# A change to a kernel

A Trainium2 kernel in raw Bass. Each change is traced through the code before it is run; then its result is given, and at the end why.

## The inputs

From the reference program:

~~~python
D_MODEL = 1024
BATCH = 1
SEQ = 512
DEPTH = 1
CHUNK = 64
Q_BLOCK = 128
SB_WIDTH = D_MODEL // 2
SB_HEAD_DIM = 64
SB_HEADS = SB_WIDTH // SB_HEAD_DIM
ML_WIDTH = D_MODEL - SB_WIDTH
ML_HEADS = 4
ML_HEAD_DIM = ML_WIDTH // ML_HEADS
MIX_WIDTH = SB_WIDTH + ML_WIDTH
CONV_WIDTH = 4
IN_SIZES = (SB_WIDTH, SB_WIDTH, SB_WIDTH, 2 * ML_WIDTH, ML_WIDTH, ML_WIDTH, ML_HEADS, ML_HEADS)
IN_WIDTH = 3 * SB_WIDTH + 4 * ML_WIDTH + 2 * ML_HEADS
PEER_HEADS = 8
PEER_NKEYS = 128
PEER_EXPERTS = PEER_NKEYS * PEER_NKEYS
PEER_TOPK = 16
PEER_QDIM = 256
PEER_HALF = PEER_QDIM // 2
PEER_TOKEN_BLOCK = 128
N_MOD = 6
EPS = 1e-6
DEPTH_2 = 2
N_META = 16
EPS_2 = 1e-5
N_A_LAYERS = DEPTH_2 // 2
N_B_LAYERS = DEPTH_2 - N_A_LAYERS
DIFF_HEAD_DIM = 64
DIFF_HEADS = D_MODEL // (2 * DIFF_HEAD_DIM)
DIFF_V_DIM = 2 * DIFF_HEAD_DIM
ROPE_THETA = 500000.0
ROT_DIM = DIFF_HEAD_DIM // 4
MLA_HEADS = D_MODEL // 64
MLA_NOPE = 64
MLA_ROPE = 32
MLA_V = 64
Q_LORA = 3 * D_MODEL // 8
CONV_W = 3
def setup_inputs(seed=0):
    out = dict(first_inputs(seed))
    for name, value in second_inputs(seed + 1).items():
        if name != "x":
            out[name + "_2"] = value
    return out
def setup_inputs(seed=0):
    import zlib
    import numpy as np
    out = dict(_drawn_inputs(seed))
    spreads = {}
    factors = {'g_norm1': 3.521,
     'b_igate': 64.0,
     'g_q_sb': 5.896,
     'g_k_sb': 5.667,
     'g_out_sb': 3.327,
     'g_out_ml': 4.29,
     'a_lambda_q1_2': 8.0,
     'a_sub_norm_2': 3.963,
     'kv_norm_2': 8.0,
     'kv_a_norm_2': 8.0,
     'b_attn_norm_2': 8.0,
     'b_q_a_norm_2': 8.0,
     'ffn_norm_2': 3.373,
     'ffn_conv_b_2': 8.0,
     'final_norm_2': 8.071}
    for name, (base, spread) in spreads.items():
        noise = np.random.default_rng([zlib.crc32(name.encode()), seed]).standard_normal(out[name].shape)
        drawn = base * np.exp(spread * noise) if base else spread * noise
        out[name] = __import__('jax').numpy.asarray(drawn.astype(out[name].dtype))
    for name, factor in factors.items():
        out[name] = (out[name] * factor).astype(out[name].dtype)
    return out
~~~

## The kernel

This version passes the check below. Parts that the changes do not touch are left out, as marked.

~~~python
from contextlib import ExitStack
import math
import numpy as np
import concourse.bass as bass
from concourse import mybir
F32 = mybir.dt.float32
F32R = mybir.dt.float32r
U32 = mybir.dt.uint32
ALU = mybir.AluOpType
ACT = mybir.ActivationFunctionType
AX = mybir.AxisListType.X
P = 128
D = 1024
DC = D // P
SEQ = 512
META = 16
L = META + SEQ
HALF = L // 2
TB = SEQ // P
BANK = 512
SB_HEADS, SB_DIM = 8, 64
ML_HEADS, ML_DIM = 4, 128
CONV1 = 4
# ... lines 24 to 26 left out
DIFF_HEADS, DIFF_DIM, DIFF_V = 8, 64, 128
MLA_HEADS, NOPE, ROPE, MLA_V = 16, 64, 32, 64
QK_MLA = NOPE + ROPE
Q_LORA, KV_LORA = 384, 256
QC, KVC = Q_LORA // P, KV_LORA // P
D_FF = 2816
FC = D_FF // P
# ... lines 34 to 39 left out
SLOT = 1024
RING = 4
# ... lines 42 to 45 left out
TURN = {}
_t = 0
for _n, _k in STAGES:
    TURN[_n] = _t
# ... lines 50 to 57 left out
RUNS = []
# ... lines 59 to 84 left out
TILES = 64
# ... lines 86 to 92 left out
    squares = 0
    groups = 0
    def __init__(self, groups, tokens):
        self.chunks = groups
        self.T = tokens
        self.q0, self.g0 = Norm.squares, Norm.groups
        Norm.squares += sum(len(g) for g in groups)
        Norm.groups += len(groups)
        self.done = Norm.groups
class Split:
    chunks = 0
# ... lines 104 to 106 left out
        self.q0, self.r0 = Split.chunks, Split.raws
        Split.chunks += DC
        Split.raws += DC - 1 if norm else 0
def build(nc, c_d, ada_d, stream, consts_d, vecs_d, tables_d, x_d, meta_d, keys_d, act_d, gates_d, out_d):
    with ExitStack() as ctx:
        def sem(name):
            return ctx.enter_context(nc.semaphore(name))
# ... lines 114 to 127 left out
        h_hi = place("h_hi", [P, DC, L], F32R)
        h_lo = place("h_lo", [P, DC, L], F32R)
        h32 = place("h32", [P, 2 * DC, L], at=at_h)
# ... lines 131 to 140 left out
        ps = ctx.enter_context(nc.psum_tensor("ps", [P, 8, BANK], F32))
        def view(at, *dims, dt=F32, rows=P, of=None):
            n = int(np.prod(dims))
            of = of if of is not None else arena_r if dt == F32R else arena
            assert at + n <= of.shape[1], (at, dims, of.shape)
            a = of[0:rows, at:at + n]
            if dt == U32:
                a = a.bitcast(dt)
            if len(dims) == 2:
                a = a.rearrange("p (a b) -> p a b", b=dims[1])
            if len(dims) == 3:
                a = a.rearrange("p (a b c) -> p a b c", b=dims[1], c=dims[2])
            if len(dims) == 4:
                a = a.rearrange("p (a b c d) -> p a b c d", b=dims[1], c=dims[2], d=dims[3])
            return a
        def cst(name, n=P, rows=P):
            return const[0:rows, CONST[name]:CONST[name] + n]
        def col(name, i=0, rows=P):
            return vec[0:rows, VEC[name] + i:VEC[name] + i + 1]
        ident, ones, ones64 = cst("ident"), cst("ones"), cst("ones64")
        xf = x[:, :, META:L]
        h_tmp = view(4448, 2, L)
        sq1 = view(0, 2, SEQ)
        rstd1 = view(1024, 2, SEQ)
        ada_w = view(5504, 2 * DC, D)
        ada_late = view(10328, 2, RING, D)
        silu_c = view(22632, D)
        qk = view(2112, 8, SEQ)
        conv_in = view(6208, 8, SEQ + CONV1 - 1)
        v_sb = view(10328, TB, SEQ)
        v_ml = view(12376, TB, SEQ)
# ... lines 172 to 176 left out
        e_row = view(21592, SEQ, rows=4)
# ... lines 178 to 188 stand in the diff
        gate_t = view(3136, SEQ)
# ... lines 190 to 215 left out
        sq2 = view(0, 2, L)
        rstd2 = view(1056, 2, L)
# ... lines 218 to 236 left out
        gated_hi = view(2208, FC, L, dt=F32R)
        gated_lo = view(2208 + FC * L, FC, L, dt=F32R)
# ... lines 239 to 257 left out
        y_out = h32[:, 0:DC, :]
# ... lines 259 to 265 left out
        vec_in, const_in, x_in = sem("vec_in"), sem("const_in"), sem("x_in")
        later_in = sem("later_in")
        ada_in = [sem(f"ada_in{k}") for k in range(4)]
# ... lines 269 to 272 left out
        slot_used = sem("slot_used")
# ... lines 274 to 277 left out
        h_split = sem("h_split")
        sq_ready = sem("sq_ready")
        sq_summed = sem("sq_summed")
        ln_done = sem("ln_done")
        rstd_ready = sem("rstd_ready")
        normed = sem("normed")
# ... lines 284 to 287 left out
        gates_taken = sem("gates_taken")
        win_taken = sem("win_taken")
# ... lines 290 to 305 left out
        conv_step = sem("conv_step")
        conv_silu = sem("conv_silu")
# ... lines 308 to 319 left out
        out_added = sem("out_added")
        q_peer_taken = sem("q_peer_taken")
# ... lines 322 to 339 left out
        y_added = sem("y_added")
        raw_taken = sem("raw_taken")
# ... lines 342 to 367 left out
        ffn_added = [sem(f"ffn_added{k}") for k in range(2)]
        o_added = [sem(f"o_added{k}") for k in range(2)]
# ... lines 370 to 379 left out
        head_made = sem("head_made")
# ... lines 381 to 386 stand in the diff
        n_in1 = Norm([every], SEQ)
        n_qk = Norm([[c] for c in range(8)], SEQ)
        n_ysb = Norm([[c] for c in range(4)], SEQ)
        n_yml = Norm([[c] for c in range(4)], SEQ)
        n_in2 = Norm([every], SEQ)
        n_diff = Norm([every], L)
        n_sub = Norm([[c] for c in range(8)], L)
        n_ffn0 = Norm([every], L)
        n_lat = Norm([every], L)
        n_ckv = Norm([[0, 1]], L)
        n_cq = Norm([[0, 1, 2]], L)
        n_ffn1 = Norm([every], L)
        n_fin = Norm([every], L)
        Split.chunks = Split.raws = 0
        s_in1 = Split(n_in1)
        s_mix = Split()
        s_in2 = Split(n_in2)
        s_diff = Split(n_diff)
        s_od = Split()
        s_ffn0 = Split(n_ffn0)
        s_om = Split()
        s_ffn1 = Split(n_ffn1)
        def pieces(T):
            return [(0, T)] if T <= BANK else [(0, HALF), (HALF, T)]
        def ms_psum(gi, T):
            return ps[:, 4 + gi % 2, 0:T] if T <= BANK else ps[:, 4 + 2 * (gi % 2):6 + 2 * (gi % 2), 0:HALF]
        def split(ap):
            return ap.rearrange("p (a b) -> p a b", b=HALF)
        def wait(eng, s, value):
            if not isinstance(value, int) or value > 0:
                eng.wait_ge(s, value)
        def turns(eng, n, body):
            body(0)
            if n == 2:
                body(1)
            elif n > 2:
                with eng.Fori(1, n) as i:
# ... lines 424 to 473 stand in the diff
                for c in group:
                    last = dve.scalar_tensor_tensor(dst(c), src(c), gain(c), r, ALU.mult, ALU.mult)
                last.then_inc(normed, 1)
        def split_normed(dve, sp, src, gain, shift=None):
            n, first = sp.norm, L - sp.norm.T
            gi = n.g0
# ... lines 480 to 489 left out
        def low_part(dve, sp, c, src, first, shift=None):
# ... lines 491 to 496 left out
        def high_normed(act, sp, c, shift=None):
# ... lines 498 to 511 left out
        def split_wait(pe, name, turn, s):
            pe.wait_ge(lo_ready, turn * RING + (s + 1 - UNSPLIT[name]))
# ... lines 514 to 517 left out
        def split_next(act, name, turn, s):
            split_slot(act, turn + (TURN[name] + 1), s)
# ... lines 520 to 534 left out
        def used(turn, s):
            return turn * RING + (s + 1)
# ... lines 537 to 542 stand in the diff
                with sp.Fori(first + 1, min(end + 1, TURNS)) as i:
                    for s in range(RING):
                        if plain:
                            sp.wait_ge(slot_used, i * RING + (s + 1 - RING))
# ... lines 547 to 551 left out
        def _(pe):
            def three(h, w):
# ... lines 554 to 574 stand in the diff
                    part = (h_hi, h_lo)[p][:, c, META:L].bitcast(F32)
                    last = pe.matmul(ps[0:36, 4, :], vec[:, o:o + 36], part,
# ... lines 577 to 579 left out
            for name, n in (("qk_sb", 2), ("v_sb", 1), ("qk_ml", 2), ("v_ml", 1), ("o_ml", 1)):
                if name.startswith("v"):
                    pe.wait_ge(win_taken, tile)
                    for s in range(RING):
# ... lines 584 to 592 left out
                        last.then_inc(slot_used, 1)
                    tile += TB
# ... lines 595 to 605 stand in the diff
                o = (0, 512, 1024, 896)[s]
                return ps[:, bank0 + o // BANK, o % BANK:o % BANK + SEQ - s * P]
# ... lines 608 to 664 left out
                last.then_inc(mb_ready, 1)
# ... lines 666 to 672 stand in the diff
            ml_scores(0)
            for h in range(ML_HEADS):
                if h + 1 < ML_HEADS:
# ... lines 676 to 681 left out
                for bank, lhs in ((6, None), (7, ones)):
                    for s in range(TB):
                        o = (0, 512, 1024, 896)[s]
                        lhsT = v_ml[:, s, h * P:(h + 1) * P] if lhs is None else lhs
                        last = pe.matmul(ps[:, bank, s * P:SEQ], lhsT, w_buf[:, h % 2, o:o + SEQ - s * P],
                                         start=s == 0, stop=s == TB - 1)
                last.then_inc(num_ready, 1)
# ... lines 689 to 704 stand in the diff
# ... lines 705 to 769 left out
# ... lines 770 to 786 stand in the diff
                        o = at0 + c * step
                        last = pe.matmul(ps[0:M, 2 * pair + b, 0:HALF], slot(s)[:, o:o + M], src[:, c, lo:hi],
                                         start=c == 0, stop=c == chunks - 1)
                return last
            def rot(src, pair, rows=P, name="swap_d"):
                for b, (lo, hi) in enumerate(pieces(L)):
# ... lines 793 to 807 stand in the diff
                        rot(raw_d[:, (s + 1) % 2, :], 2 + (s + 1) % 2).then_inc(rot_ready, 1)
            turns(pe, 4, qk_tiles)
            pe.wait_ge(raw_taken, 16)
# ... lines 811 to 884 left out
            for u in range(n + 3):
# ... lines 886 to 889 left out
# ... lines 890 to 933 stand in the diff
                slot_wait(pe, turn + k // RING, k % RING)
# ... lines 935 to 1018 left out
            for u in range(n + 3):
# ... lines 1020 to 1023 left out
# ... lines 1024 to 1042 stand in the diff
            exp_log(act)
            act.wait_ge(x_in, 16)
# ... lines 1045 to 1054 left out
            for name, n in (("qk_sb", 8), ("v_sb", 4), ("qk_ml", 8), ("v_ml", 4), ("o_ml", 4)):
                if name == "qk_ml":
                    act.wait_ge(pads_zeroed, 5)
                    act.wait_ge(row_min, 2)
# ... lines 1059 to 1064 stand in the diff
                        continue
                    if name == "qk_sb":
# ... lines 1067 to 1070 left out
                    src = ps[:, t % 4, :]
                    if name == "o_ml":
                        act.activation(sig_o[:, t, :], src, ACT.Sigmoid).then_inc(win_taken, 1)
                    else:
# ... lines 1075 to 1087 stand in the diff
                act.activation(z_buf[:, h % 2, :], ps[:, 0:3, :].rearrange("p a b -> p (a b)")[:, 0:1280], ACT.Copy,
                               scale=SB_DIM ** -0.5).then_inc(z_copied, 1)
# ... lines 1090 to 1099 left out
            sb_copy(1)
# ... lines 1101 to 1107 stand in the diff
                if h + 2 < SB_HEADS:
                    sb_copy(h + 2)
                if h == SB_HEADS - 1:
# ... lines 1111 to 1120 stand in the diff
                act.wait_ge(mb_ready, h + 1)
# ... lines 1122 to 1137 left out
                high_mixed(c)
# ... lines 1139 to 1148 stand in the diff
                for s in range(RING):
                    act.wait_ge(slot_used, used(TURN["peer_q"] + i, s))
                    act.activation(at(q_peer, RING * i + s), ps[:, s, :], ACT.Copy).then_inc(q_peer_taken, 1)
# ... lines 1152 to 1241 left out
            for j in range(2):
# ... lines 1243 to 1253 stand in the diff
                return ps[0:rows, 2 * k:2 * k + 2, 0:HALF]
# ... lines 1255 to 1306 left out
            def high_head(c):
                act.wait_ge(normed, n_sub.g0 + c + 1)
                act.activation(h_hi[:, c, :], o_d[:, c, :], ACT.Copy).then_inc(h_hi_ready, 1)
# ... lines 1310 to 1319 stand in the diff
                def up(i):
                    name = f"ffn_in{k}"
                    for e in range(2):
                        act.wait_ge(slot_used, used(i + TURN[name], 2 * e))
                        wait(act, fconv_step[k], i * 6 + (3 * e - 3))
                        act.activation(split(a_pad[:, e, CONV2 - 1:]), pair(2 * e), ACT.Copy).then_inc(a_taken[k], 1)
                        split_next(act, name, i, 2 * e)
                        act.wait_ge(fconv_step[k], i * 6 + (3 * e + 3))
                        act.activation(u_ffn[:, e, :], u_ffn[:, e, :], ACT.Silu).then_inc(fsilu_done[k], 1)
                        split_next(act, name, i, 2 * e + 1)
# ... lines 1330 to 1342 stand in the diff
            for k in range(6):
                act.wait_ge(slot_used, used(t0, k))
                dst = ckv[:, k, :] if k < 2 else kr_raw[0:QK_MLA, :] if k == 2 else cq[:, k - 3, :]
# ... lines 1346 to 1398 left out
            for s in range(RING):
                split_slot(act, TURN["o_mla"], s)
# ... lines 1401 to 1414 stand in the diff
                first, end, unsplit, _ = RUNS[run]
# ... lines 1416 to 1426 left out
        def _(dve):
# ... lines 1428 to 1471 left out
            for k in range(LOG_SEQ):
                dve.wait_ge(row_step, k + 2)
                src, dst = f_pad[k % 2], f_pad[(k + 1) % 2]
                dve.tensor_tensor(dst[:, SEQ:], src[:, SEQ:], src[:, SEQ - (1 << k):2 * SEQ - (1 << k)], ALU.add)\
# ... lines 1476 to 1483 stand in the diff
                dve.tensor_tensor(w_buf[:, h % 2, :], ps[:, 3:6, :].rearrange("p a b -> p (a b)")[:, 0:1280],
                                  z_buf[:, h % 2, :], ALU.add).then_inc(logw_ready, 1)
# ... lines 1486 to 1502 stand in the diff
                wait(dve, between_ready, h - 1)
                dve.scalar_tensor_tensor(sp_buf[:, h % 2, :], z, -1.0, z, ALU.mult, ALU.min).then_inc(nabs_ready, 1)
            def sb_softplus(h):
                z, sp = z_buf[:, h % 2, :], sp_buf[:, h % 2, :]
# ... lines 1507 to 1510 left out
            for h in range(SB_HEADS):
                if h + 1 < SB_HEADS:
# ... lines 1513 to 1526 stand in the diff
                        dve.wait_ge(max_step, k + 1)
                        src, dst = m_pad[k % 2], m_pad[(k + 1) % 2]
# ... lines 1529 to 1724 left out
            def pair(k, rows=P):
                return ps[0:rows, 2 * k:2 * k + 2, 0:HALF]
# ... lines 1727 to 1812 left out
            def ffn(k, n, sp):
                split_normed(dve, sp, lambda c: x[:, c, :], lambda c: col("ffn_norm", DC * k + c))
                dve.memset(a_pad[:, :, 0:CONV2 - 1], 0.0).then_inc(ffn_zero, 1)
                def up(i):
                    for e in range(2):
                        f = i * 2 + e
                        s0 = i * 6 + 3 * e
                        u = u_ffn[:, e, :]
                        def column(name, width, j, f=f):
                            o = VEC[name] + FC * width * k + j
                            if isinstance(f, int):
                                return vec[:, o + width * f:o + width * f + 1]
                            return vec[:, bass.ds(f * width + o, 1)]
                        dve.wait_ge(a_taken[k], f + 1)
                        wait(dve, gated_split[k], i * 2 + (e - 1))
                        dve.tensor_scalar(u, a_pad[:, e, 0:L], column("ffn_conv_w", CONV2, 0), column("ffn_conv_b", 1, 0),
                                          ALU.mult, ALU.add).then_inc(fconv_step[k], 1)
                        for j in range(1, CONV2):
                            dve.wait_ge(fconv_step[k], s0 + j)
                            dve.scalar_tensor_tensor(u, a_pad[:, e, j:j + L], column("ffn_conv_w", CONV2, j), u,
                                                     ALU.mult, ALU.add).then_inc(fconv_step[k], 1)
                        dve.wait_ge(fsilu_done[k], f + 1)
                        dve.wait_ge(slot_used, used(i + TURN[f"ffn_in{k}"], 2 * e + 1))
                        dve.tensor_tensor(split(u), split(u), pair(2 * e + 1), ALU.mult).then_inc(ffn_gated[k], 1)
                        dve.wait_ge(gated_hi_done[k], f + 1)
                        dve.tensor_tensor(at(gated_lo, f), u, at(gated_hi, f), ALU.subtract).then_inc(gated_split[k], 1)
# ... lines 1839 to 1845 stand in the diff
            dve.wait_ge(rstd_ready, n_lat.done)
            r = rstd2[:, n_lat.g0 % 2, :]
# ... lines 1848 to 1880 left out
            for u in range(n + 1):
# ... lines 1882 to 1889 left out
                if u:
# ... lines 1891 to 1895 left out
                    dve.tensor_scalar(p, p, sm_rec[:, v % 4:v % 4 + 1], None, ALU.mult).then_inc(m_scaled, 1)
            for c in range(DC):
# ... lines 1898 to 1904 stand in the diff
# ... lines 1905 to 1928 left out
        down = np.zeros((DC, P, 3 * SLOT), f32)
# ... lines 1930 to 1961 left out
    put("g_q_sb", np.tile(a["g_q_sb"][0], 2)[:, None])
    put("g_k_sb", np.tile(a["g_k_sb"][0], 2)[:, None])
# ... lines 1964 to 1990 left out
        half = rot_dim // 2
# ... lines 1992 to 2024 left out
~~~

## The check

Each version is built for the chip and then run in the instruction-level simulator with its race detector on. The run must end, and the outputs must be finite and agree with the reference within bounds. A version can fail by a data race, a semaphore race, a deadlock, NaN or inf, wrong values, a read of memory that it has not written, or a refusal by the build. The simulator fills memory that was never written with NaN and refuses most reads of bytes that still belong to an earlier tile.

## Change 1, to the kernel above

~~~diff
--- before.py
+++ after.py
@@ -178,11 +178,11 @@
         n_row = view(22104, SEQ, rows=4)
         u_col = view(22616, TB, ML_HEADS)
         den = view(2112, 2, SEQ)
-        floor = view(23656, ML_HEADS, SEQ)
+        floor = view(3136, ML_HEADS, SEQ)
         z_buf = view(0, 2, 1280, of=work_w)
         sp_buf = view(2560, 2, 1280, of=work_w)
         w_buf = view(5120, 2, 1280, of=work_w)
-        conv = h32[:, 0:DC, 0:SEQ]
+        conv = [view(23656, SEQ)] + [conv_in[:, c, 0:SEQ] for c in range(DC - 1)]
         mixed = h32[:, DC:2 * DC, META:L]
         idx1 = view(2112, SEQ)
         idx2 = view(2624, SEQ)
@@ -381,6 +381,7 @@
         m_made, m_max, m_nmax, m_prob = sem("m_made"), sem("m_max"), sem("m_nmax"), sem("m_prob")
         m_rec, m_scaled, m_turned = sem("m_rec"), sem("m_scaled"), sem("m_turned")
         m_kept, m_av, m_taken = sem("m_kept"), sem("m_av"), sem("m_taken")
+        out_normed = sem("out_normed")
         stored = sem("stored")
         every = list(range(DC))
         Norm.squares = Norm.groups = 0
@@ -424,50 +425,54 @@
                     body(i)
         def at(t, k):
             return t[:, k, :] if isinstance(k, int) else t[:, bass.ds(k, 1), :].rearrange("p o n -> p (o n)")
-        def norm_sums(pe, n, lhsT):
-            k = n.q0
+        def norm_sums(pe, n, lhsT, only=None):
+            k = 0
             for g, group in enumerate(n.chunks):
                 gi = n.g0 + g
-                wait(pe, ln_done, gi - 1)
                 dst = ms_psum(gi, n.T)
                 for j, _ in enumerate(group):
-                    pe.wait_ge(sq_ready, k + 1)
-                    src = (sq1 if n.T == SEQ else sq2)[:, k % 2, :]
-                    for b, (lo, hi) in enumerate(pieces(n.T)):
-                        last = pe.matmul(dst if n.T == SEQ else dst[:, b, :], lhsT, src[:, lo:hi],
-                                         start=j == 0, stop=j == len(group) - 1)
-                    last.then_inc(sq_summed, 1)
+                    if only is None or k in only:
+                        if j == 0:
+                            wait(pe, ln_done, gi - 1)
+                        pe.wait_ge(sq_ready, n.q0 + k + 1)
+                        src = (sq1 if n.T == SEQ else sq2)[:, (n.q0 + k) % 2, :]
+                        for b, (lo, hi) in enumerate(pieces(n.T)):
+                            last = pe.matmul(dst if n.T == SEQ else dst[:, b, :], lhsT, src[:, lo:hi],
+                                             start=j == 0, stop=j == len(group) - 1)
+                        last.then_inc(sq_summed, 1)
                     k += 1
+        def norm_square(act, n, src, k, ready=None):
+            c = [c for group in n.chunks for c in group][k]
+            wait(act, sq_summed, n.q0 + k - 1)
+            if ready is not None:
+                ready(c)
+            act.activation((sq1 if n.T == SEQ else sq2)[:, (n.q0 + k) % 2, :], src(c), ACT.Square).then_inc(sq_ready, 1)
+        def norm_root(act, n, g, scale, eps):
+            gi = n.g0 + g
+            act.wait_ge(sq_summed, n.q0 + sum(len(group) for group in n.chunks[:g + 1]))
+            wait(act, normed, gi - 1)
+            r = (rstd1 if n.T == SEQ else rstd2)[:, gi % 2, :]
+            act.activation(r if n.T == SEQ else split(r), ms_psum(gi, n.T), ACT.Ln,
+                           bias=col("eps", eps), scale=scale).then_inc(ln_done, 1)
+            act.wait_ge(ln_done, gi + 1)
+            act.activation(r, r, ACT.Exp, scale=-0.5).then_inc(rstd_ready, 1)
         def norm_rstd(act, n, src, scale, eps, ready=None, behind=None):
-            at_q = [n.q0]
-            def squares(g):
-                for c in n.chunks[g]:
-                    k = at_q[0]
-                    wait(act, sq_summed, k - 1)
-                    if ready is not None:
-                        ready(c)
-                    act.activation((sq1 if n.T == SEQ else sq2)[:, k % 2, :], src(c), ACT.Square).then_inc(sq_ready, 1)
-                    at_q[0] += 1
-            squares(0)
-            summed = n.q0
-            for g, group in enumerate(n.chunks):
-                gi = n.g0 + g
-                if g + 1 < len(n.chunks):
-                    squares(g + 1)
-                summed += len(group)
-                act.wait_ge(sq_summed, summed)
-                wait(act, normed, gi - 1)
-                r = (rstd1 if n.T == SEQ else rstd2)[:, gi % 2, :]
-                act.activation(r if n.T == SEQ else split(r), ms_psum(gi, n.T), ACT.Ln,
-                               bias=col("eps", eps), scale=scale).then_inc(ln_done, 1)
-                act.wait_ge(ln_done, gi + 1)
-                act.activation(r, r, ACT.Exp, scale=-0.5).then_inc(rstd_ready, 1)
-                if behind is not None:
-                    behind(g)
+            k = 0
+            for g in range(len(n.chunks) + 1):
+                if g < len(n.chunks):
+                    for _ in n.chunks[g]:
+                        norm_square(act, n, src, k, ready)
+                        k += 1
+                if g:
+                    norm_root(act, n, g - 1, scale, eps)
+                    if behind is not None:
+                        behind(g - 1)
         def exp_log(act):
             act.preload_act_table_set("natural_log_exp_and_others")
-        def norm_apply(dve, n, src, gain, dst):
+        def norm_apply(dve, n, src, gain, dst, only=None):
             for g, group in enumerate(n.chunks):
+                if only not in (None, g):
+                    continue
                 gi = n.g0 + g
                 dve.wait_ge(rstd_ready, gi + 1)
                 r = (rstd1 if n.T == SEQ else rstd2)[:, gi % 2, :]
@@ -537,6 +542,7 @@
         block = ctx.enter_context(nc.Block())
         @block.sync
         def _(sp):
+            sp.wait_ge(x_in, 16)
             for s in range(RING):
                 sp.dma_start(ring[:, s, :], stream[s]).then_inc(slot_loaded[s], 16)
             for first, end, unsplit, plain in RUNS:
@@ -554,21 +560,31 @@
                 return (w[0], h[0]), (w[0], h[1]), (w[1], h[0])
             def weights(s, lo, hi):
                 return w_hi[:, s, lo:hi], w_lo[:, s, lo:hi]
-            def tile1(name, turn, s, bank, sp=None, between=None):
+            def part1(s, c, bank):
+                h = h_hi[:, c, META:L], h_lo[:, c, META:L]
+                for p, (w, v) in enumerate(three(h, weights(s, c * P, (c + 1) * P))):
+                    last = pe.matmul(ps[:, bank, :], w, v, start=c == 0 and p == 0, stop=c == DC - 1 and p == 2)
+                return last
+            def tile1(name, turn, s, bank, between=None):
                 split_wait(pe, name, turn, s)
                 for c in range(DC):
-                    if sp is not None:
-                        pe.wait_ge(h_split, sp.q0 + c + 1)
-                    h = h_hi[:, c, META:L], h_lo[:, c, META:L]
-                    for p, (w, v) in enumerate(three(h, weights(s, c * P, (c + 1) * P))):
-                        last = pe.matmul(ps[:, bank, :], w, v, start=c == 0 and p == 0, stop=c == DC - 1 and p == 2)
+                    last = part1(s, c, bank)
                     if c == DC - 1:
                         last.then_inc(slot_used, 1)
                     if between is not None and c % 2:
                         between(c // 2)
+            def first_tiles(name, sp, part):
+                for s in range(2):
+                    split_wait(pe, name, TURN[name], s)
+                for c in range(DC):
+                    pe.wait_ge(h_split, sp.q0 + c + 1)
+                    for s in range(2):
+                        last = part(s, c, s)
+                        if c == DC - 1:
+                            last.then_inc(slot_used, 1)
             pe.wait_ge(const_in, 16)
             norm_sums(pe, n_in1, ones)
-            pe.wait_ge(h_split, s_in1.q0 + DC)
+            first_tiles("qk_sb", s_in1, part1)
             for c in range(DC):
                 o = VEC["w_gates"] + 36 * c
                 for p in range(2):
@@ -595,11 +611,16 @@
                 else:
                     for i in range(n):
                         for s in range(RING):
-                            wait(pe, win_taken, tile - 3)
-                            tile1(name, TURN[name] + i, s, s)
+                            if tile >= 2:
+                                wait(pe, win_taken, tile - 3)
+                                tile1(name, TURN[name] + i, s, s)
                             tile += 1
-            pe.wait_ge(gates_taken, 2)
-            norm_sums(pe, n_qk, ones64)
+                            if name == "qk_ml" and s + i == 0:
+                                pe.wait_ge(gates_taken, 2)
+                            if name == "qk_ml" and RING * i + s:
+                                norm_sums(pe, n_qk, ones64, [RING * i + s - 1])
+                if name == "v_ml":
+                    norm_sums(pe, n_qk, ones64, [7])
             pe.wait_ge(normed, n_qk.done)
             pe.wait_ge(win_taken, 28)
             def causal(bank0, s):
@@ -666,7 +687,7 @@
             def ml_scores(h):
                 wait(pe, wqk_ready, h)
                 for s in range(TB):
-                    last = pe.matmul(causal(0, s), conv[:, 4 + h, s * P:(s + 1) * P], conv[:, h, s * P:SEQ],
+                    last = pe.matmul(causal(0, s), conv[4 + h][:, s * P:(s + 1) * P], conv[h][:, s * P:SEQ],
                                      start=True, stop=True)
                 last.then_inc(mqk_ready, 1)
             ml_decay(0)
@@ -689,16 +710,19 @@
             norm_sums(pe, n_yml, ones)
             pe.wait_ge(wqk_ready, ML_HEADS)
             pe.wait_ge(dec_ready, 4 * ML_HEADS)
-            for t in range(DC):
+            first_tiles("w_out", s_mix, part1)
+            for t in range(2, DC):
                 wait(pe, out_added, t - 3)
-                tile1("w_out", TURN["w_out"] + t // 4, t % 4, t % 4, s_mix if t == 0 else None)
-            norm_sums(pe, n_in2, ones)
+                tile1("w_out", TURN["w_out"] + t // 4, t % 4, t % 4)
+                norm_sums(pe, n_in2, ones, [t - 2])
+            norm_sums(pe, n_in2, ones, [6, 7])
             pe.wait_ge(out_added, DC)
             def q_tiles(i):
-                for s in range(RING):
-                    t = RING * i + s
-                    wait(pe, q_peer_taken, t - 3)
-                    tile1("peer_q", TURN["peer_q"] + i, s, s, s_in2 if isinstance(i, int) and i == 0 and s == 0 else None)
+                if isinstance(i, int):
+                    first_tiles("peer_q", s_in2, part1)
+                for s in range(2 if isinstance(i, int) else 0, RING):
+                    wait(pe, q_peer_taken, i * RING + (s - 3))
+                    tile1("peer_q", TURN["peer_q"] + i, s, s)
             turns(pe, 4, q_tiles)
             pe.wait_ge(q_peer_taken, QH)
             pe.wait_ge(later_in, 32)
@@ -770,17 +794,18 @@
             pe.wait_ge(act_split, last_step * 4 + 4)
             share(t0 + 47, ((0, 0), (0, 1)), (early_hi, early_lo), last_step * 16)
             share(t0 + 47, ((0, 2), (0, 3)), late_parts(last_step % 2), last_step * 16 + DC)
-            def tile2(name, turn, s, pair, sp=None):
+            def part2(s, c, pair):
+                h = h_hi[:, c, :], h_lo[:, c, :]
+                for p, (w, v) in enumerate(three(h, weights(s, c * P, (c + 1) * P))):
+                    for b, (lo, hi) in enumerate(pieces(L)):
+                        last = pe.matmul(ps[:, 2 * pair + b, 0:HALF], w, v[:, lo:hi], start=c == 0 and p == 0,
+                                         stop=c == DC - 1 and p == 2)
+                return last
+            def tile2(name, turn, s, pair):
                 split_wait(pe, name, turn, s)
                 for c in range(DC):
-                    if sp is not None:
-                        pe.wait_ge(h_split, sp.q0 + c + 1)
-                    h = h_hi[:, c, :], h_lo[:, c, :]
-                    for p, (w, v) in enumerate(three(h, weights(s, c * P, (c + 1) * P))):
-                        for b, (lo, hi) in enumerate(pieces(L)):
-                            last = pe.matmul(ps[:, 2 * pair + b, 0:HALF], w, v[:, lo:hi], start=c == 0 and p == 0,
-                                             stop=c == DC - 1 and p == 2)
-                return last
+                    last = part2(s, c, pair)
+                last.then_inc(slot_used, 1)
             def tile2_plain(s, src, pair, chunks=DC, at0=0, step=P, M=P):
                 for c in range(chunks):
                     for b, (lo, hi) in enumerate(pieces(L)):
@@ -793,15 +818,16 @@
                     last = pe.matmul(ps[0:rows, 2 * pair + b, 0:HALF], tab(name, rows, rows), src[0:rows, lo:hi],
                                      start=True, stop=True)
                 return last
-            pe.wait_ge(y_added, TILES * DC)
             norm_sums(pe, n_diff, ones)
             pe.wait_ge(tables_in, 16)
             def qk_tiles(i):
+                if isinstance(i, int):
+                    first_tiles("qk_diff", s_diff, part2)
                 for s in range(RING):
                     t = RING * i + s
-                    wait(pe, raw_taken, t + -1)
-                    tile2("qk_diff", TURN["qk_diff"] + i, s, s % 2,
-                          s_diff if isinstance(i, int) and i == 0 and s == 0 else None).then_inc(slot_used, 1)
+                    if s >= 2 or not isinstance(i, int):
+                        wait(pe, raw_taken, t + -1)
+                        tile2("qk_diff", TURN["qk_diff"] + i, s, s % 2)
                     if s or not isinstance(i, int) or i:
                         pe.wait_ge(raw_taken, t)
                         wait(pe, rope_step, t * 3 + -6)
@@ -890,44 +916,45 @@
                 if u >= 3:
                     d_out(u - 3)
             norm_sums(pe, n_sub, ones)
-            def out_tiles(name, k, sp):
-                for t in range(DC):
+            def out_tiles(name, k, sp, n):
+                first_tiles(name, sp, part2)
+                for t in range(2, DC):
                     wait(pe, o_added[k], t - 1)
-                    tile2(name, TURN[name] + t // 4, t % 4, t % 2, sp if t == 0 else None).then_inc(slot_used, 1)
-            out_tiles("o_diff", 0, s_od)
-            def ffn(k, n, sp):
-                norm_sums(pe, n, ones)
+                    tile2(name, TURN[name] + t // 4, t % 4, t % 2)
+                    norm_sums(pe, n, ones, [t - 2])
+                norm_sums(pe, n, ones, [6, 7])
+            out_tiles("o_diff", 0, s_od, n_ffn0)
+            def ffn(k, sp, after):
                 def up(i):
                     name = f"ffn_in{k}"
                     for e in range(2):
+                        if isinstance(i, int) and e == 0:
+                            first_tiles(name, sp, part2)
+                            continue
                         wait(pe, a_taken[k], i * 2 + (e - 1))
-                        tile2(name, i + TURN[name], 2 * e, 2 * e, sp if isinstance(i, int) and i == 0 and e == 0 else None)\
-                            .then_inc(slot_used, 1)
+                        tile2(name, i + TURN[name], 2 * e, 2 * e)
                         wait(pe, ffn_gated[k], i * 2 + (e - 1))
-                        tile2(name, i + TURN[name], 2 * e + 1, 2 * e + 1).then_inc(slot_used, 1)
+                        tile2(name, i + TURN[name], 2 * e + 1, 2 * e + 1)
                 turns(pe, FC // 2, up)
                 pe.wait_ge(gated_split[k], FC)
-                def down(i):
-                    for t in range(4):
-                        wait(pe, ffn_added[k], i * 4 + (t - 3))
-                        for q in range(3):
-                            s = 3 * t + q
-                            split_wait(pe, f"ffn_out{k}", i * 3 + (TURN[f"ffn_out{k}"] + s // RING), s % RING)
-                            for c in range(8):
-                                f = 8 * q + c
-                                if f >= FC:
-                                    continue
-                                g = gated_hi[:, f, :], gated_lo[:, f, :]
-                                for p, (w, v) in enumerate(three(g, weights(s % RING, c * P, (c + 1) * P))):
-                                    for b, (lo, hi) in enumerate(pieces(L)):
-                                        last = pe.matmul(ps[:, 2 * t + b, 0:HALF], w, v[:, lo:hi],
-                                                         start=f == 0 and p == 0, stop=f == FC - 1 and p == 2)
-                            last.then_inc(slot_used, 1)
-                turns(pe, 2, down)
+                for t in range(DC):
+                    wait(pe, ffn_added[k], t - 1)
+                    for q in range(3):
+                        s = 3 * t + q
+                        split_wait(pe, f"ffn_out{k}", TURN[f"ffn_out{k}"] + s // RING, s % RING)
+                        for c in range(8 * q, min(8 * q + 8, FC)):
+                            g = gated_hi[:, c, :], gated_lo[:, c, :]
+                            for p, (w, v) in enumerate(three(g, weights(s % RING, c % 8 * P, (c % 8 + 1) * P))):
+                                for b, (lo, hi) in enumerate(pieces(L)):
+                                    last = pe.matmul(ps[:, 2 * (t % 2) + b, 0:HALF], w, v[:, lo:hi],
+                                                     start=c == 0 and p == 0, stop=c == FC - 1 and p == 2)
+                        last.then_inc(slot_used, 1)
+                    if t >= 2:
+                        norm_sums(pe, after, ones, [t - 2])
+                norm_sums(pe, after, ones, [6, 7])
             pe.wait_ge(o_added[0], DC)
-            ffn(0, n_ffn0, s_ffn0)
+            ffn(0, s_ffn0, n_lat)
             pe.wait_ge(ffn_added[0], DC)
-            norm_sums(pe, n_lat, ones)
             pe.wait_ge(normed, n_lat.done)
             turn = TURN["mla"]
             def mla_slot(k):
@@ -1024,19 +1051,21 @@
                 if u >= 3:
                     m_out(u - 3)
             pe.wait_ge(m_taken, MLA_HEADS)
-            out_tiles("o_mla", 1, s_om)
+            out_tiles("o_mla", 1, s_om, n_ffn1)
             pe.wait_ge(o_added[1], DC)
-            ffn(1, n_ffn1, s_ffn1)
-            pe.wait_ge(ffn_added[1], DC)
-            norm_sums(pe, n_fin, ones)
+            ffn(1, s_ffn1, n_fin)
         @block.scalar
         def _(act):
+            def fetch_modulation(k):
+                act.dma_start(ada_w[:, 4 * k:4 * k + 4, :], ada_d[:, 4 * k:4 * k + 4, :]).then_inc(ada_in[k], 16)
             act.dma_start(silu_c, c_d).then_inc(vec_in, 16)
             act.dma_start(vec[:, :], vecs_d).then_inc(vec_in, 16)
+            fetch_modulation(0)
+            fetch_modulation(1)
             act.dma_start(x[:, :, META:L], x_d).then_inc(x_in, 16)
             act.dma_start(const[:, :], consts_d).then_inc(const_in, 16)
-            for k in range(4):
-                act.dma_start(ada_w[:, 4 * k:4 * k + 4, :], ada_d[:, 4 * k:4 * k + 4, :]).then_inc(ada_in[k], 16)
+            fetch_modulation(2)
+            fetch_modulation(3)
             act.dma_start(x[:, :, 0:META], meta_d).then_inc(later_in, 16)
             act.wait_ge(vec_in, 32)
             act.activation(silu_c, silu_c, ACT.Silu).then_inc(silu_c_ready, 1)
@@ -1059,6 +1088,10 @@
                     act.activation(e_row, e_row, ACT.Exp).then_inc(row_act, 1)
                     act.wait_ge(row_act, 1)
                     act.activation(e_row, e_row, ACT.Ln, bias=1.0).then_inc(row_act, 1)
+                if name == "o_ml":
+                    for c in range(DC):
+                        act.wait_ge(conv_step, CONV1 * (c + 1))
+                        act.activation(conv[c], conv[c], ACT.Silu).then_inc(conv_silu, 1)
                 for t in range(n):
                     if name.startswith("v"):
                         split_next(act, name, 0, t)
@@ -1075,13 +1108,17 @@
                         dst = qk[:, t, :] if name == "qk_sb" else conv_in[:, t, CONV1 - 1:]
                         act.activation(dst, src, ACT.Copy).then_inc(win_taken, 1)
                         split_next(act, name, t // 4, t % 4)
+                    if name == "qk_ml":
+                        if t:
+                            norm_root(act, n_qk, t - 1, 1.0 / SB_DIM, 0)
+                        norm_square(act, n_qk, lambda c: qk[:, c, :], t, lambda c: act.wait_ge(win_taken, 8))
                 if name == "v_sb":
                     act.wait_ge(ada_done, 12)
+                if name == "v_ml":
+                    norm_root(act, n_qk, 7, 1.0 / SB_DIM, 0)
                 for b in range(TB if name.startswith("v") else 0):
                     act.activation((v_sb if name == "v_sb" else v_ml)[:, b, :], ps[:, b, :], ACT.Copy).then_inc(win_taken, 1)
-            act.wait_ge(win_taken, 8)
             exp_log(act)
-            norm_rstd(act, n_qk, lambda c: qk[:, c, :], 1.0 / SB_DIM, 0)
             def sb_copy(h):
                 act.wait_ge(z_ready, h + 1)
                 wait(act, logw_ready, h - 1)
@@ -1101,7 +1138,7 @@
             for h in range(SB_HEADS):
                 if h + 1 < SB_HEADS:
                     sb_log(h + 1)
-                if h == 5:
+                if h == 3:
                     act.wait_ge(max_step, MAX_STEPS)
                     act.activation(e_row, e_row, ACT.Exp, scale=-1.0).then_inc(row_act, 1)
                 sb_weights(h)
@@ -1111,10 +1148,6 @@
                     for k in range(ML_HEADS):
                         act.wait_ge(floor_made, k + 1)
                         act.activation(floor[:, k, :], ps[:, 7, :], ACT.Copy).then_inc(floor_ready, 1)
-            for c in range(8):
-                act.wait_ge(conv_step, 4 * (c + 1))
-                act.activation(conv[:, c, :], conv[:, c, :], ACT.Silu).then_inc(conv_silu, 1)
-            exp_log(act)
             norm_rstd(act, n_ysb, lambda c: mixed[:, c, :], 1.0 / SB_DIM, 0, lambda c: act.wait_ge(y_taken, c + 1))
             act.wait_ge(u_col_ready, 1)
             for h in range(ML_HEADS):
@@ -1139,10 +1172,15 @@
             norm_rstd(act, n_yml, lambda c: mixed[:, 4 + c, :], 1.0 / ML_DIM, 0, lambda c: act.wait_ge(ml_out, c + 1),
                       lambda g: gated_chunk(g - 1) if g else None)
             gated_chunk(3)
-            for t in range(DC):
-                split_next(act, "w_out", t // 4, t % 4)
+            def split_and_square(name, n, src, ready):
+                for t in range(DC):
+                    split_next(act, name, t // 4, t % 4)
+                    if t:
+                        norm_square(act, n, src, t - 1, ready)
+                norm_square(act, n, src, DC - 1, ready)
+            split_and_square("w_out", n_in2, lambda c: xf[:, c, :], lambda c: act.wait_ge(out_added, c + 1))
             act.dma_start(keys, keys_d).then_inc(later_in, 16)
-            norm_rstd(act, n_in2, lambda c: xf[:, c, :], 1.0 / D, 0, lambda c: act.wait_ge(out_added, c + 1))
+            norm_root(act, n_in2, 0, 1.0 / D, 0)
             for c in range(DC):
                 high_normed(act, s_in2, c, lambda c: mod[:, 3 * DC + c:3 * DC + c + 1])
             def q_copy(i):
@@ -1243,11 +1281,11 @@
                 high_gated(last_step * 4 + 2 + j, early_hi[:, j, :], early[:, last_step % 2, j, :])
             for s in range(RING):
                 split_next(act, "experts", 47, s)
-            act.wait_ge(y_added, TILES * DC)
             act.dma_start(table, tables_d).then_inc(tables_in, 16)
             exp_log(act)
             act.wait_ge(later_in, 32)
-            norm_rstd(act, n_diff, lambda c: x[:, c, :], 1.0 / D, 1)
+            norm_rstd(act, n_diff, lambda c: x[:, c, :], 1.0 / D, 1,
+                      lambda c: act.wait_ge(y_added, (TILES - 1) * DC + c + 1))
             for c in range(DC):
                 high_normed(act, s_diff, c)
             def pair(k, rows=P):
@@ -1310,10 +1348,9 @@
             norm_rstd(act, n_sub, lambda c: o_d[:, c, :], 1.0 / DIFF_V, 1, lambda c: act.wait_ge(o_taken, c + 1),
                       lambda g: high_head(g - 1) if g else None)
             high_head(7)
-            for t in range(DC):
-                split_next(act, "o_diff", t // 4, t % 4)
-            def ffn(k, n, sp, ready):
-                norm_rstd(act, n, lambda c: x[:, c, :], 1.0 / D, 1, ready)
+            split_and_square("o_diff", n_ffn0, lambda c: x[:, c, :], lambda c: act.wait_ge(o_added[0], c + 1))
+            def ffn(k, n, sp, after):
+                norm_root(act, n, 0, 1.0 / D, 1)
                 for c in range(DC):
                     high_normed(act, sp, c)
                 act.wait_ge(ffn_zero, k + 1)
@@ -1330,13 +1367,17 @@
                         act.wait_ge(ffn_gated[k], i * 2 + (e + 1))
                         act.activation(at(gated_hi, i * 2 + e), u_ffn[:, e, :], ACT.Copy).then_inc(gated_hi_done[k], 1)
                 turns(act, FC // 2, up)
-                def down(i):
-                    for s in range(RING):
-                        split_next(act, f"ffn_out{k}", i, s)
-                turns(act, 5, down)
-            ffn(0, n_ffn0, s_ffn0, lambda c: act.wait_ge(o_added[0], c + 1))
-            exp_log(act)
-            norm_rstd(act, n_lat, lambda c: x[:, c, :], 1.0 / D, 1, lambda c: act.wait_ge(ffn_added[0], c + 1))
+                def square(t):
+                    norm_square(act, after, lambda c: x[:, c, :], t, lambda c: act.wait_ge(ffn_added[k], c + 1))
+                for s in range(3 * DC):
+                    if s < 3 * DC - RING:
+                        split_next(act, f"ffn_out{k}", s // RING, s % RING)
+                    if s % 3 == 2 and s > 3:
+                        square(s // 3 - 1)
+                square(DC - 1)
+                exp_log(act)
+            ffn(0, n_ffn0, s_ffn0, n_lat)
+            norm_root(act, n_lat, 0, 1.0 / D, 1)
             act.wait_ge(ffn_added[0], DC)
             act.dma_start(table, tables_d).then_inc(tables_in, 16)
             t0 = TURN["mla"]
@@ -1401,14 +1442,14 @@
                 act.wait_ge(m_taken, 4 * s + 4)
                 for c in (2 * s, 2 * s + 1):
                     act.activation(h_hi[:, c, :], o_m[:, c, :], ACT.Copy).then_inc(h_hi_ready, 1)
-            for t in range(DC):
-                split_next(act, "o_mla", t // 4, t % 4)
-            ffn(1, n_ffn1, s_ffn1, lambda c: act.wait_ge(o_added[1], c + 1))
-            exp_log(act)
-            norm_rstd(act, n_fin, lambda c: x[:, c, :], 1.0 / D, 1, lambda c: act.wait_ge(ffn_added[1], c + 1))
-            act.wait_ge(normed, n_fin.done)
-            act.dma_start(out_d, y_out[:, :, META:L]).then_inc(stored, 16)
-            act.wait_ge(stored, 16)
+            split_and_square("o_mla", n_ffn1, lambda c: x[:, c, :], lambda c: act.wait_ge(o_added[1], c + 1))
+            ffn(1, n_ffn1, s_ffn1, n_fin)
+            norm_root(act, n_fin, 0, 1.0 / D, 1)
+            for half in range(2):
+                act.wait_ge(out_normed, half + 1)
+                c = slice(half * DC // 2, (half + 1) * DC // 2)
+                act.dma_start(out_d[:, c, :], y_out[:, c, META:L]).then_inc(stored, 16)
+            act.wait_ge(stored, 32)
         @block.gpsimd
         def _(pool):
             def low_parts(run):
@@ -1476,8 +1517,23 @@
                     .then_inc(row_step, 1)
             dve.wait_ge(row_step, LOG_SEQ + 2)
             dve.tensor_tensor(n_row, i_row, f_pad[1][:, SEQ:], ALU.subtract).then_inc(row_step, 1)
-            norm_apply(dve, n_qk, lambda c: qk[:, c, :], lambda c: col("g_q_sb" if c < 4 else "g_k_sb"),
-                       lambda c: qk[:, c, :])
+            def qk_normed(g):
+                norm_apply(dve, n_qk, lambda c: qk[:, c, :], lambda c: col("g_q_sb" if c < 4 else "g_k_sb"),
+                           lambda c: qk[:, c, :], g)
+            for c in range(DC):
+                dve.wait_ge(win_taken, 12 + c + 1)
+                wait(dve, conv_step, CONV1 * c)
+                for j in range(CONV1):
+                    src = conv_in[:, c, j:j + SEQ]
+                    w = col("conv_w", CONV1 * c + j)
+                    if j == 0:
+                        dve.tensor_scalar(conv[c], src, w, None, ALU.mult).then_inc(conv_step, 1)
+                    else:
+                        dve.wait_ge(conv_step, CONV1 * c + j)
+                        dve.scalar_tensor_tensor(conv[c], src, w, conv[c], ALU.mult, ALU.add).then_inc(conv_step, 1)
+                if c:
+                    qk_normed(c - 1)
+            qk_normed(DC - 1)
             def sb_logw(h):
                 dve.wait_ge(between_ready, h + 1)
                 wait(dve, y_ready, h - 1)
@@ -1486,17 +1542,6 @@
             def sb_take(pair):
                 dve.wait_ge(y_ready, 2 * pair + 2)
                 dve.tensor_copy(mixed[:, pair, :], ps[:, 6, :]).then_inc(y_taken, 1)
-            def sb_conv(c):
-                dve.wait_ge(win_taken, 20)
-                for j in range(CONV1):
-                    src = conv_in[:, c, j:j + SEQ]
-                    w = col("conv_w", CONV1 * c + j)
-                    if j == 0:
-                        dve.tensor_scalar(conv[:, c, :], src, w, None, ALU.mult).then_inc(conv_step, 1)
-                    else:
-                        dve.wait_ge(conv_step, CONV1 * c + j)
-                        dve.scalar_tensor_tensor(conv[:, c, :], src, w, conv[:, c, :], ALU.mult, ALU.add)\
-                            .then_inc(conv_step, 1)
             def sb_nabs(h):
                 z = z_buf[:, h % 2, :]
                 dve.wait_ge(z_copied, h + 1)
@@ -1513,14 +1558,10 @@
                     sb_nabs(h + 1)
                 if h >= 2 and h % 2 == 0:
                     sb_take(h // 2 - 1)
-                if h < SB_HEADS // 2:
-                    sb_conv(2 * h)
                 if h + 1 < SB_HEADS:
                     sb_softplus(h + 1)
                 sb_logw(h)
-                if h < SB_HEADS // 2:
-                    sb_conv(2 * h + 1)
-                if h == 4:
+                if h == 2:
                     dve.wait_ge(row_step, ROW_STEPS)
                     dve.tensor_scalar(m_pad[0][:, SEQ:], n_row, 0.0, None, ALU.max).then_inc(max_step, 1)
                     for k in range(LOG_SEQ):
@@ -1839,7 +1880,7 @@
                 turns(dve, FC // 2, up)
                 for t in range(DC):
                     dve.wait_ge(slot_used, used(TURN[f"ffn_out{k}"], 3 * t + 2))
-                    dve.tensor_tensor(split(x[:, t, :]), split(x[:, t, :]), pair(t % 4), ALU.add).then_inc(ffn_added[k], 1)
+                    dve.tensor_tensor(split(x[:, t, :]), split(x[:, t, :]), pair(t % 2), ALU.add).then_inc(ffn_added[k], 1)
                 dve.wait_ge(ffn_added[k], DC)
             out_add("o_diff", 0)
             ffn(0, n_ffn0, s_ffn0)
@@ -1898,7 +1939,12 @@
                 low_part(dve, s_om, c, o_m[:, c, :], 0)
             out_add("o_mla", 1)
             ffn(1, n_ffn1, s_ffn1)
-            norm_apply(dve, n_fin, lambda c: x[:, c, :], lambda c: col("final_norm", c), lambda c: y_out[:, c, :])
+            dve.wait_ge(rstd_ready, n_fin.done)
+            for c in range(DC):
+                last = dve.scalar_tensor_tensor(y_out[:, c, :], x[:, c, :], col("final_norm", c),
+                                                rstd2[:, n_fin.g0 % 2, :], ALU.mult, ALU.mult)
+                if c % (DC // 2) == DC // 2 - 1:
+                    last.then_inc(out_normed, 1)
 def feature_slots(w):
     K, N = w.shape
     return w.reshape(K // P, P, N // P, P).transpose(2, 1, 0, 3).reshape(N // P, P, (K // P) * P)
~~~

### Trace

1. Hunks in order.
- Views: `floor` moves to 3136..5184. `conv` becomes a list: 23656..24168, then `conv_in[:, c, 0:SEQ]`.
- New semaphore `out_normed`.
- `norm_sums` and `norm_apply` gain `only`. `norm_rstd` is split into `norm_square` and `norm_root`.
- `sp` waits for `x_in`. `part1`, `part2` and `first_tiles` interleave two tiles per chunk (banks 0 and 1, or pairs 0 and 1).
- The n_qk sums move into qk_ml/v_ml, and `gates_taken` is waited for there.
- The w_out, out_tiles and ffn-down loops carry the next norm's sums. Down uses `t % 2` pairs.
- The PE's `y_added` wait is removed, and ACT's wait becomes one per chunk.
- The modulation DMAs are reordered. Silu on conv moves to o_ml. The max scan moves from h 4/5 to h 2/3. The output is stored in halves.

2. Do `conv` in-place writes destroy taps? Chunk c reads `conv_in[:, c, j:j+512]` and writes `conv_in[:, c-1, 0:512]`.
- c=0 writes 23656. c=1 writes chunk 0, whose four reads ended at `wait(dve, conv_step, 4)`. c=7 writes chunk 6 after conv_step 28.
- The inputs: win_taken counts 8 + 4 before qk_ml, so `12 + c + 1` is exactly chunk c's copy.
- Silu on conv[c] waits for 4(c+1). DVE's next chunk writes conv[c+1], a different slot. The ranges stay apart.

3. Is 23656 free that early? `ada_w` ends at 5504+16384=21888 and `silu_c` at 22632+1024=23656, so the printed views leave it free. The hidden views cannot be checked.

4. Does the `m_pad` scan, now at h=2, land on conv data that must live longer? ACT waits for `pads_zeroed, 5` before any `conv_in` copy. If that 5 counts the scan pads with the conv pads, `m_pad` cannot share `conv_in`. This is an inference; the views are left out.
- The relative schedule is the old one: DVE at h, ACT at h+1. ACT at h=3 has issued `sb_log(4)` and weights 0..2 before waiting, as 5 did against 4.

5. Does `floor` overwrite live q or k? It covers qk chunks 2 to 5. It is written by ACT at h=7, after `sb_copy(7)` (issued at h=5) has waited for z_ready 8, so the last score matmul has read qk. `den` ends at 3136, where floor starts. `gate_t` also starts at 3136, beside `idx1`/`idx2` of the peer stage, which follows the mixing.

6. n_qk handshake. Groups are gi 1..8, banks 5, 4, 5...
- ACT t=0: copy, square 0. t=1: copy, root 0 needs sum 0, which PE issues after tile 1. t=7: root 6 needs sum 6, issued after tile 7; then square 7. `[7]` follows v_ml's matmuls; ACT's root 7 comes after the v_ml splits and before the copies.
- PE needs none of those copies to reach `[7]`. Root t-1 waits for normed t-1; at t=3 that is 2, from `qk_normed(0)` after conv 1, needing win_taken 14, which ACT passed at t=1. No cycle.
- Bank 4 held the gates; `pe.wait_ge(gates_taken, 2)` precedes the first sum.

7. `tile >= 2` skips the two tiles made by `first_tiles`, which increments slot_used twice, slot 0 first. Counts agree. The gates matmuls now follow tiles whose last chunk waited for h_split DC, so the removed full wait is covered.

8. out_tiles with squares: ACT does split 0, split 1, square 0, split 2, square 1, and so on.
- At t=2 PE sums 0; square 0 needs only o_added 1. Square 2 needs one sum, issued at t=2. At the end, square 7 needs six sums, issued by t=7. Closed.
- Banks: n_ffn0 is gi 27, banks 6,7; n_ffn1 is gi 31, banks 6,7. Tiles use 0..3. n_in2 is gi 17, bank 5, whose last user gi 15 is covered by ln_done 16.

9. ffn down: t uses pair t%2 and waits for ffn_added t-1, which covers t-2's read; DVE reads `pair(t % 2)`. n_lat (28) and n_fin (32) use banks 4,5, last read in up, and `gated_split, FC` closes that.
- ACT makes 20 splits. Square 0 comes at s=5, square 6 at s=23, then 7. PE at t=2 needs slots 6..8, split at s=2..4, before square 0. At t=7 it needs slots 21..23, split at s=17..19, before square 5 at s=20. No circular wait.
- `sq2`/`rstd2` end at 2112; gated starts at 2208.

10. `first_tiles` in up replaces slots 0,1 into pairs 0,1 for i=0, e=0; e=1 then waits for a_taken 1. In `q_tiles` the looped trips start at s=0 with `i * RING + (s - 3)`; the int trip starts at 2. In `qk_tiles` the s=1 rotation still waits for raw_taken.

11. n_diff: was the removed `pe.wait_ge(y_added, TILES * DC)` more than redundant? Before, ACT waited for all 512 before any square. Now square 0 needs 505, and PE writes n_diff (gi 18) into banks 4,5 while DVE may still read later y chunks.
- If those chunks stand in banks 4 or 5, this is a bank race: the Trainium skill's PSUM page says TensorE writes and VectorE reads of one bank and quadrant must be kept apart. `share`'s banks are in left-out lines, so this cannot be settled. x itself is safe: chunk c waits for 504+c+1.

12. Start and end. ACT issues the x DMA without depending on `sp`, so the `x_in` wait ends. Each `ada_in[k]` keeps one DMA.
- At the end, out_normed rises after chunks 3 and 7, each half is stored after its own count, and stored 32 covers both DMAs. Nothing printed waits for n_fin's `normed` any more.
- Exp and Ln sit before the Silu/Sigmoid of o_ml, then `exp_log` follows; ffn ends with `exp_log` before its root.

13. Weighing: the counts, buffer lifetimes and handshakes close on printed lines. The riskiest new access is PE's n_diff sum into banks 4,5, whose square 0 needs only y_added 505; no printed line closes it, and none shows y in those banks. The riskiest one that closes is the conv in-place write, by `wait(dve, conv_step, CONV1 * c)`. With no fault established, a pass is forecast, with a data race at n_diff as the main alternative.

Verdict before the run: it passes the check (chance of passing: 64 in 100).

### Result

The version passed the check.

## Why change 1 passed

A near version deadlocked:

~~~text
DeadlockException: Deadlock detected!
simulate(): machine quiescent with 12 timeline(s) still parked — deadlock:
  Core 0: ACT waits for DVE, DVE waits for ACT.
  The program has branches, so an instruction said to be still to come may never run.
  Core 0: ACT is stuck at I-11056 (Activation, kernel.py:455): normed (Sem126) is 1 and must be >= 2. DVE I-14683 (TensorScalarPtr, kernel.py:478) would add 1, but comes 20 instructions after I-14647, where DVE is stuck; 30 more instructions would add to it.
[cut]
~~~

From that version to this one:

~~~diff
--- before.py
+++ after.py
@@ -470,6 +470,8 @@
         def exp_log(act):
             act.preload_act_table_set("natural_log_exp_and_others")
-        def norm_apply(dve, n, src, gain, dst):
+        def norm_apply(dve, n, src, gain, dst, only=None):
             for g, group in enumerate(n.chunks):
+                if only not in (None, g):
+                    continue
                 gi = n.g0 + g
                 dve.wait_ge(rstd_ready, gi + 1)
@@ -1516,4 +1518,7 @@
             dve.wait_ge(row_step, LOG_SEQ + 2)
             dve.tensor_tensor(n_row, i_row, f_pad[1][:, SEQ:], ALU.subtract).then_inc(row_step, 1)
+            def qk_normed(g):
+                norm_apply(dve, n_qk, lambda c: qk[:, c, :], lambda c: col("g_q_sb" if c < 4 else "g_k_sb"),
+                           lambda c: qk[:, c, :], g)
             for c in range(DC):
                 dve.wait_ge(win_taken, 12 + c + 1)
@@ -1527,6 +1532,7 @@
                         dve.wait_ge(conv_step, CONV1 * c + j)
                         dve.scalar_tensor_tensor(conv[c], src, w, conv[c], ALU.mult, ALU.add).then_inc(conv_step, 1)
-            norm_apply(dve, n_qk, lambda c: qk[:, c, :], lambda c: col("g_q_sb" if c < 4 else "g_k_sb"),
-                       lambda c: qk[:, c, :])
+                if c:
+                    qk_normed(c - 1)
+            qk_normed(DC - 1)
             def sb_logw(h):
                 dve.wait_ge(between_ready, h + 1)
~~~

The easiest place to break is the ring ACT–DVE inside qk_ml. In `norm_root`, `wait(act, normed, gi - 1)` makes group g=2 of `n_qk` (gi 3) wait for `normed` 2. That count can only come from DVE's first `qk_normed`. ACT meets this wait at t=3, after the copy that raises `win_taken` to 16.

The line that keeps it right is `if c:` with `qk_normed(c - 1)` inside the conv loop. After conv chunk 1, which needs `win_taken` 14, DVE applies group 0. That needs `rstd_ready` 2, which root 0 gave at t=1, so `normed` reaches 2.

The near version ran `norm_apply` for all groups after the whole conv loop. Conv chunk 4 waits for `win_taken` 17, which is ACT's t=4 copy, behind the root at t=3. The message fits: ACT is stuck with `normed` at 1 needing 2, and DVE's I-14683 would add 1 but comes 20 instructions after I-14647, where DVE is stuck. That I-14647 stands at chunk 4's `win_taken` wait is likely, since the printed part does not name DVE's semaphore.

The rule, that each engine's waits must be met by work not behind its own stuck instruction, comes from the code and the message.

On a chip. No chip run of this version is shown, and a pass in the simulator leaves that open.

The trace in hindsight. The forecast was right. Step 6 decided it: it ran t=3, found `normed` 2 and traced it to `qk_normed(0)` after conv 1, which is the very link missing in the near version.

Step 10 is false in "e=1 then waits for a_taken 1": at i=0, e=1 the value `i * 2 + (e - 1)` is 0, so `wait` emits nothing. That tile goes into pair 2, so no harm follows.

Step 13 names the conv in-place write as the riskiest closed access rather than the ring of step 6. Steps 3, 4 and 11 rested on left-out lines, step 4 on an inference about the pads. The run reports no race at n_diff in the simulator; the banks of y remain unprinted.

To carry over. When a norm's roots on one engine are interleaved with copies that feed another engine's loop, run the first few trips of both and check that the consumer's increments the roots wait for come before that loop's next wait on a later copy.
